# A change to a kernel

A Trainium2 kernel in raw Bass. Each change is traced through the code before it is run; then its result is given, and at the end why.

## The inputs

From the reference program:

~~~python
D_MODEL = 1024
BATCH = 1
SEQ = 512
DEPTH = 2
MEM_LEN = 256
EPS = 1e-6
SSM_HEADS = 16
SSM_HEAD_DIM = 64
D_SSM = SSM_HEADS * SSM_HEAD_DIM
SSM_GROUPS = 4
SSM_STATE = 128
SSM_CONV = 4
SSM_CHUNK = 128
CONV_CH = D_SSM + 2 * SSM_GROUPS * SSM_STATE
MLA_HEADS = 16
QK_NOPE = 64
QK_ROPE = 32
V_DIM = 64
Q_LORA = 384
KV_LORA = 256
D_ATTN = MLA_HEADS * V_DIM
ROPE_THETA = 10000.0
Q_BLOCK = 128
D_MIX = D_SSM + D_ATTN
_O1 = D_SSM
_O2 = _O1 + CONV_CH
_O3 = _O2 + SSM_HEADS
_O4 = _O3 + Q_LORA
_O5 = _O4 + KV_LORA
D_IN = _O5 + QK_ROPE
IN_SPLITS = (_O1, _O2, _O3, _O4, _O5)
MEM_HEADS = 4
MEM_HEAD_DIM = D_MODEL // MEM_HEADS
D_FF = 2816
FFN_CONV = 3
CTX_LEN = 256
GRID_W = 64
N_MIXERS = 3
HEAD_DIM = 64
N_HEADS = D_MODEL // HEAD_DIM
N_KV_HEADS = max(1, N_HEADS // 4)
NA_WIN_H = 8
NA_WIN_W = 16
NA_QCOLS = 16
NA_KCOLS = NA_QCOLS + NA_WIN_W
SWA_RADIUS = 128
D_FF_2 = ((8 * D_MODEL // 3 + 127) // 128) * 128
CONV_W = 3
RMS_EPS = 1e-6
NEG_INF = -1e30
def setup_inputs(seed=0):
    out = dict(first_inputs(seed))
    for name, value in second_inputs(seed + 1).items():
        if name != "x":
            out[name + "_2"] = value
    return out
def setup_inputs(seed=0):
    import zlib
    import numpy as np
    out = dict(_drawn_inputs(seed))
    spreads = {}
    factors = {'ssm_norm': 3.758,
     'q_norm': 4.401,
     'attn_out_norm': 3.351,
     'norm_mem_q': 8.0,
     'norm_mem_kv': 8.0,
     'norm_ffn': 3.464,
     'ffn_conv_b': 3.363,
     'g_attn_2': 8.0,
     'g_ffn_2': 6.501,
     'na_g_q_2': 8.0,
     'na_g_k_2': 8.0,
     'na_rpb_2': 6.698,
     'swa_g_q_2': 8.0,
     'swa_g_k_2': 8.0,
     'swa_sink_2': 8.0,
     'ffn_conv_b_2': 6.983}
    for name, (base, spread) in spreads.items():
        noise = np.random.default_rng([zlib.crc32(name.encode()), seed]).standard_normal(out[name].shape)
        drawn = base * np.exp(spread * noise) if base else spread * noise
        out[name] = jnp.asarray(drawn.astype(out[name].dtype))
    for name, factor in factors.items():
        out[name] = (out[name] * factor).astype(out[name].dtype)
    return out
~~~

## The kernel

This version passes the check below. Parts that the changes do not touch are left out, as marked.

~~~python
from contextlib import ExitStack
import numpy as np
import concourse.bass as bass
from concourse import mybir
F32 = mybir.dt.float32
F32R = mybir.dt.float32r
I32 = mybir.dt.int32
ALU = mybir.AluOpType
ACT = mybir.ActivationFunctionType
AX = mybir.AxisListType
P = 128
SEQ, CTX, DM = 512, 256, 1024
LAYERS = 2
KD = DM // P
# ... lines 15 to 18 left out
XBC = (SSM_HEADS * SSM_DIM + 2 * GROUPS * STATE) // P
# ... lines 20 to 22 left out
MLA_HEADS, PAIRS = 16, 8
MEM = 256
MEM_HEADS = 4
FF = 2816 // P
FTAPS = 3
HEADS, HD, KV_HEADS = 16, 64, 4
# ... lines 29 to 32 left out
TILE = 1024
# ... lines 34 to 59 left out
class Linear:
    def __init__(self, key, tile0, split0, chunk0, n_m, n_k):
        self.tile0, self.split0, self.chunk0, self.n_m, self.n_k = tile0, split0, chunk0, n_m, abs(n_k)
        self.split = key[0] not in WHOLE
        self.per_m = -(-n_k // 8) if n_k else 1
        self.tiles = n_m * self.per_m if n_k >= 0 else 2 * self.n_k // 2
        self.done = tile0 + self.tiles
        self.pairs = n_k < 0
        self.used, self.used0 = ("tile_used", split0) if self.split else ("raw_used", tile0)
def place_linears():
    at, tile, split, chunk = {}, 0, 0, 0
    for key, n_m, n_k in linears():
        lin = at[key] = Linear(key, tile, split, chunk, n_m, n_k)
# ... lines 73 to 76 left out
        lin.freed = chunk
    return at, tile
def columns():
# ... lines 80 to 100 left out
def build(nc, a_stream, a_x, a_mem, a_ctx, a_pos, a_cols, a_const, a_bias, a_mod, a_out):
    L, n_tiles = place_linears()
    COL, n_cols = columns()
    with ExitStack() as stack:
        place = {}
        def sb(name, shape, dt=F32):
            place[name] = nc.sbuf_base
            return stack.enter_context(nc.sbuf_tensor(name, shape, dt))
        def rounded(name, shape):
            return nc.alloc_sbuf_tensor_at(name + "_parts", shape, F32R, offset=place[name])
        def sem(name):
            return stack.enter_context(nc.semaphore(name))
# ... lines 113 to 117 left out
        ctx = sb("ctx", [P, KD, CTX])
        hc = sb("hc", [P, KD, CTX])
        sq = sb("sq", [P, 4, SEQ])
        conv = sb("conv", [P, 4, SEQ])
# ... lines 122 to 132 left out
        gain = sb("gain", [P, LAYERS, 2, KD, 2])
# ... lines 134 to 154 left out
        ps = stack.enter_context(nc.psum_tensor("ps", [P, 8, 512], F32))
# ... lines 156 to 205 left out
        rest_mq, rest_ffn, rest_ssm = chunks_at(0), chunks_at(FF * SEQ), chunks_at(4096)
# ... lines 207 to 209 left out
        rest_ctx = [lines_parts[:, k // 2, k % 2 * CTX:(k % 2 + 1) * CTX] for k in range(6)] + [last512[:, :CTX], last512[:, CTX:]]
# ... lines 211 to 221 left out
        S = {}
# ... lines 223 to 234 left out
        landed = [sem(f"landed{i}") for i in range(RING)]
        bias_in = [sem(f"bias_in{i}") for i in range(2)]
        mod_landed = [sem(f"mod_landed{i}") for i in range(MOD_TILES)]
        x_in = [sem(f"x_in{k}") for k in range(KD)]
# ... lines 239 to 259 stand in the diff
                self.sums = 1 + self.tail if columns else 0
                self.halves = halves
                self.turned = turned
                self.turned0 = sum(m.turned is not None for m in norms)
                self.counted = columns < 2
# ... lines 265 to 272 left out
            def split(self, k):
# ... lines 274 to 283 left out
            def ready(self, k):
                return [("normed", self.normed0 + k + 1)]
        def squares_act(act, nm, src, ready, chunks=None, before={}):
            for k in chunks or range(nm.n):
                if k in before:
                    before[k]()
                if k == 0:
                    wait(act, "norm_mm", nm.mm0)
                for name, value in ready(k):
                    wait(act, name, value)
                if k >= 4 and nm.adds:
                    act.wait_ge(S["sq_added"], nm.add0 + max(1, k - 4))
                elif k >= 4:
                    act.wait_ge(S["norm_mm"], nm.mm0 + k - 3)
                act.activation(sq[:, k % 4, :nm.w], src(k), ACT.Square).then_inc(S["sq_ready"], 1)
        def squares_pool(pool, nm, chunks=None):
            for k in chunks or range(1, nm.adds + 1):
                pool.wait_ge(S["sq_ready"], nm.sq0 + k + 1)
                if k == 1:
                    wait(pool, "rstd_ready", nm.i)
                else:
                    pool.wait_ge(S["sq_added"], nm.add0 + k - 1)
                pool.tensor_tensor(std[:, :nm.w], sq[:, 0, :nm.w] if k == 1 else std[:, :nm.w], sq[:, k % 4, :nm.w], ALU.add)\
                    .then_inc(S["sq_added"], 1)
        def norm_pe(pe, nm, only=None):
            wait(pe, "std_ready", nm.i)
# ... lines 310 to 326 left out
        def spread_pe(pe, nm):
            pe.wait_ge(S["rstd_ready"], nm.i + 1)
            for t in range(nm.w // P):
                mm = pe.matmul(ps[:, nm.turned, t * P:(t + 1) * P], nm.stats()[3][:, t:t + 1].to_broadcast([P, P]), ident, start=True, stop=True)
            mm.then_inc(S["spread"], 1)
        def root_act(act, nm):
            if nm.turned is None:
                act.wait_ge(S["norm_mm"], nm.mm0 + nm.sums)
            else:
                act.wait_ge(S["turned_sum"], nm.turned0 + 1)
            wait(act, "rstd_ready", nm.i)
            total, root, half_var, _ = nm.stats()
            act.activation(root, total, ACT.Sqrt, bias=col("eps"), scale=1.0 / nm.features).then_inc(S["std_ready"], 1)
            if nm.exact:
                act.activation(half_var, total, ACT.Identity, bias=col("half_eps"), scale=-0.5 / nm.features)\
                   .then_inc(S["var_ready"], 1)
        def inverse_dve(dve, nm, spread=True):
            total, t, half_var, r = nm.stats()
            if nm.turned is not None and nm.columns:
                dve.wait_ge(S["norm_mm"], nm.mm0 + nm.sums)
                n = QB * nm.columns
                dve.tensor_reduce(sum_t[:, 0:n], ps[:, nm.bank, 0:nm.sums * n].rearrange("p (n t) -> p t n", t=n), AX.X, ALU.add)                   .then_inc(S["turned_sum"], 1)
            dve.wait_ge(S["std_ready"], nm.i + 1)
            wait(dve, "normed", nm.normed0)
            dve.reciprocal(r, t).then_inc(S["newton" if nm.exact else "rstd_ready"], 1)
# ... lines 352 to 362 left out
            elif spread:
                dve.wait_ge(S["spread"], nm.turned0 + 1)
# ... lines 365 to 370 left out
        def scale_dve(dve, nm, src, gain_of, dst, chunks=None, ready=lambda k: ()):
            for k in chunks or range(nm.n):
                for name, value in ready(k):
                    wait(dve, name, value)
                dve.scalar_tensor_tensor(out=dst(k), in0=src(k), scalar=gain_of(k), in1=nm.rows(), op0=ALU.mult,
                                         op1=ALU.mult).then_inc(S["normed" if nm.counted else "final_done"], 1)
        def norm_dve(dve, nm, src, gain_of, dst, **kw):
# ... lines 378 to 387 stand in the diff
                dve.scalar_tensor_tensor(out=slot(nm, k), in0=src(k), scalar=gain_of(k), in1=nm.rows(), op0=ALU.mult,
                                         op1=ALU.mult).then_inc(S["normed"], 1)
            def leave(k):
                dve.wait_ge(S["half_ready"], nm.half0 + k + 1)
                to, top = rest(k), high(k).bitcast(F32)
# ... lines 393 to 399 left out
                ins.then_inc(S["rest_ready"], 1)
# ... lines 401 to 408 left out
        def high_act(act, nm, high, shift=None, moved=None, chunks=None):
            for k in chunks or range(nm.n):
                act.wait_ge(S["normed"], nm.normed0 + k + 1)
                to, of_ = high(k), slot(nm, k)
                if moved:
                    wait(act, "rest_ready", nm.half0 + k - 3)
                    act.activation(by_columns(moved(k), False), by_columns(of_, True), ACT.Identity, bias=shift(k))
                    act.activation(by_columns(to, False), by_columns(of_, True), ACT.Identity, bias=shift(k)).then_inc(S["half_ready"], 1)
                elif shift:
                    act.activation(to, of_, ACT.Identity, bias=shift(k)).then_inc(S["half_ready"], 1)
                else:
                    act.activation(to, of_, ACT.Copy).then_inc(S["half_ready"], 1)
# ... lines 421 to 452 left out
        def high(act, lin, i, c):
            high_first(act, lin, i, c)
            high_second(act, lin, i, c)
        def rest(eng, lin, i, c):
# ... lines 457 to 460 left out
            eng.wait_ge(S["h_half"], i * 4 + (lin.split0 + c + 1))
            wait(eng, "raw_half", i * 4 + (lin.split0 + c))
            eng.tensor_tensor(side_of(lin, i, c, 0, to), side_of(lin, i, c, 0, raw), side_of(lin, i, c, 0, top), ALU.subtract)\
               .then_inc(S["raw_half"], 1)
            eng.wait_ge(S["h_ready"], i * 4 + (lin.split0 + c + 1))
            wait(eng, "raw_used", i * 4 + t)
# ... lines 467 to 474 left out
        def rests(eng, lin, also=None):
            def step(i, js):
                for j in js:
                    rest(eng, lin, i, j + 2)
                    if also:
                        also(i, j)
# ... lines 481 to 484 left out
        def highs(act, lin, then={}):
# ... lines 486 to 490 left out
            pe.matmul(out, w_h, x_h, start=start, stop=False)
            pe.matmul(out, w_h, x_r, start=False, stop=False)
            return pe.matmul(out, w_r, x_h, start=False, stop=stop)
        def banks_of(lin, n_tok=4):
# ... lines 495 to 501 stand in the diff
            def chunk(i, j):
                first = isinstance(i, int) and i == 0 and j == 0
                if isinstance(i, int) and i * u + j < u:
                    if after and j in after:
                        wait(pe, "lin_free", after[j])
                else:
                    pe.wait_ge(S["lin_free"], lin.chunk0 + i * u + (j + 1 - u))
# ... lines 509 to 531 left out
            def step(i, js):
                for j in js:
                    chunk(i, j)
                    if hook and j > 0:
                        hook(i, j - 1)
# ... lines 537 to 543 stand in the diff
        def hooks(**at):
            def hook(i, j, u=4):
# ... lines 546 to 552 stand in the diff
                    high_first(eng, lin, i, j + 2)
                eng.wait_ge(S[lin.used], lin.used0 + i * (u * lin.per_m) + (j + 1) * lin.per_m)
                if half is high:
                    high_second(eng, lin, i, j + 2)
                elif half:
                    half(eng, lin, i, j + 2)
                op(i, j, i * u + j)
            if lin.n_m >= u:
# ... lines 561 to 567 stand in the diff
            per = TILE // width
            for t in range(lin.tiles):
                half, t_in = divmod(t, KD // per)
                if t_in == 0 and after is None:
                    wait(pe, "lin_free", lin.chunk0)
                slot_at = (lin.tile0 + t) % 2
                pe.wait_ge(S["raw_half"], lin.split0 + t + 1)
                for kk in range(per):
# ... lines 576 to 581 left out
                    for tok in range(n_tok):
                        x_h, x_r = lhs(k, tok)
                        at = bank + half * n_tok + tok
                        if k == 0 and after:
                            wait(pe, "lin_free", after.get(at, lin.chunk0))
# ... lines 587 to 595 left out
        def rows_act(act, lin, n_tok, width, dst, then={}, bank=0):
            per = KD * width // TILE
            for t in range(lin.tiles):
# ... lines 599 to 601 left out
                if t % per == per - 1:
                    act.wait_ge(S["tile_used"], lin.split0 + t + 1)
                    at = bank + t // per * n_tok
                    act.activation(dst(t // per), ps[:, at:at + n_tok, :width], ACT.Copy).then_inc(S["lin_free"], 1)
        class Pass:
            def __init__(self, n, u0, units):
                self.n, self.u0, self.units = n, u0, units
                self.scores, self.turned = (4 * 512, 5 * 512), (6 * 512, 7 * 512)
                self.prob, self.probT = prob, probT
# ... lines 611 to 620 left out
        def att_pe(pe, A, p, half, par, first, last, fill={}):
# ... lines 622 to 652 left out
            before = None if first else A.units(p - 1, half + par - 1, 1 - par)
# ... lines 654 to 671 left out
        def att_dve(dve, A, p, half, par, first, last, then={}):
# ... lines 673 to 701 left out
        def att_act(act, A, p, half, par, first, last, then={}):
# ... lines 703 to 729 left out
        def sums_dve(dve, A, p, n, bank, lower, at, evac, before):
            hs, sums = (slice(0, HD), slice(HD, P)) if lower else (slice(HD, P), slice(0, HD))
# ... lines 732 to 735 left out
        def out_dve(dve, inverses, bank, lower, width, dst, evac, order=lambda v, _: v):
# ... lines 737 to 753 left out
        def mla_pass(l):
            def units(p, half, par):
                out = []
                for a in range(2):
                    for b in range(QB):
                        w = (b + 1) * P
                        s = 2 * par + a
                        out.append(dict(
                            w=w, keys=[(0, w)], qk=[(qT[:, s, b * P:w], lambda lo, hi, s=s: kT[:, s, lo:hi])],
                            ready=[("q_evac", 2 * (l * PAIRS + p) + a + 1), ("k_evac", l * PAIRS + p + 1)],
# ... lines 764 to 798 left out
        def mla_pe(pe, l):
            A = mla_pass(l)
# ... lines 801 to 825 left out
        def mla_dve(dve, l):
            A = mla_pass(l)
# ... lines 828 to 830 left out
            def sums(p, n):
# ... lines 832 to 838 left out
                def then(n):
                    if n >= LAG:
                        sums(p, n - LAG)
                        if last:
                            for m in range(1, QB):
                                sums(p, m)
                    elif not first:
                        sums(p - 1, n - LAG + MLA_UNITS)
                    if n in (3, 4) and not last:
                        evac_q(p + 1, 1 - par, n - 3)
# ... lines 849 to 853 left out
        def mla_act(act, l):
            A = mla_pass(l)
# ... lines 856 to 877 left out
                    pool.tensor_tensor(std[:, :], h[:, p, :], h[:, p, :], ALU.mult).then_inc(S["sq_added"], 1)
# ... lines 879 to 882 left out
                    pool.tensor_tensor(std[:, :], std[:, :], sq[:, 0, :], ALU.add).then_inc(S["sq_added"], 1)
# ... lines 884 to 887 left out
        def rope_dve(dve):
# ... lines 889 to 892 left out
            step = [0]
# ... lines 894 to 904 left out
            src = ang
            for part in (p1, p2, p3):
                chain(dve.scalar_tensor_tensor(out=red, in0=turns, scalar=-part, in1=src, op0=ALU.mult, op1=ALU.add))
                src = red
# ... lines 909 to 1127 left out
        def xbc_act(act, l):
            def op(i, j, m):
# ... lines 1130 to 1133 left out
                act.wait_ge(S["lin_free"], L["xbc", l].chunk0 + m + 1)
                act.activation(xbc[:, m, :], conv[:, j, :], ACT.Silu).then_inc(S["xbc_ready"], 1)
# ... lines 1136 to 1139 left out
        CB_UPC = LAYERS * (XBC + 2 * FF) + 2 * FF
        TAPS_AT = {}
        at = 0
        for l in range(LAYERS):
            TAPS_AT["xbc", l] = at
            at += (TAPS - 2) * XBC
            TAPS_AT["up", l] = at
            at += (FTAPS - 2) * 2 * FF
# ... lines 1148 to 1154 stand in the diff
                for n, (w, shift) in enumerate(taps):
                    if n:
                        dve.wait_ge(S["conv_tap"], taps0 + m * inner + n)
                    if shift > 0:
                        to, of = conv[:, j, shift:width], ps[:, j, 0:width - shift]
                    else:
                        to, of = conv[:, j, 0:width + shift], ps[:, j, -shift:width]
                    dve.scalar_tensor_tensor(out=to, in0=of, scalar=w(m), in1=to, op0=ALU.mult, op1=ALU.add)\
# ... lines 1163 to 1171 stand in the diff
                act.activation(conv[:, j, :width], ps[:, j, :width], ACT.Identity, bias=col(key_b, m),
                               scale=col(key_w, m + base_tap * 2 * FF)).then_inc(S["conv_base"], 1)
                if j % 2:
                    act.wait_ge(S["lin_free"], lin.chunk0 + m)
                    act.activation(conv[:, j - 1, :width], conv[:, j - 1, :width], ACT.Silu).then_inc(S["silu_ready"], 1)
                if then:
# ... lines 1178 to 1185 stand in the diff
                    rest(pool, lin, i, 2 * q + 3)
                pool.wait_ge(S["silu_ready"], pair0 + i * 2 + (q + 1))
                pool.wait_ge(S["lin_free"], lin.chunk0 + i * 4 + (2 * q + 2))
                pool.tensor_tensor(glu[:, i * 2 + q, :width], conv[:, 2 * q, :width], conv[:, 2 * q + 1, :width], ALU.mult)\
# ... lines 1190 to 1199 stand in the diff
            at += L[key].tiles
        PAIRS_G = FF // 2
        def down_pe(pe, key, width, ready, hook={}):
            lin = L[key]
            for n in range(lin.tiles):
# ... lines 1205 to 1210 left out
                for m in range(4):
# ... lines 1212 to 1214 left out
                    for kk in range(2):
                        k = 2 * pair + kk
                        if k == 0 and half == 0:
                            wait(pe, "lin_free", lin.chunk0 - 3 + m)
# ... lines 1219 to 1224 left out
        def down_tiles(lin, eng, body, used=True):
            for n in range(lin.tiles):
                if used:
                    eng.wait_ge(S["tile_used"], lin.split0 + n + 1)
                body(n)
        def g_high_act(act, key, pair0, width, n):
            if n < L[key].tiles:
                pair, t = n % PAIRS_G, (L[key].tile0 + n) % 2
                act.wait_ge(S["glu_ready"], pair0 + 2 * pair + 2)
# ... lines 1234 to 1236 left out
        def split_input(eng, key, width, n):
            if n < L[key].tiles:
                pair, t = n % PAIRS_G, (L[key].tile0 + n) % 2
                eng.wait_ge(S["gh_ready"], D_AT[key] + n + 1)
                eng.tensor_tensor(g_rest[t][:, :, :width], glu[:, 2 * pair:2 * pair + 2, :width],
                                  g_high[t][:, :, :width].bitcast(F32), ALU.subtract).then_inc(S["g_ready"], 1)
        def down_act(act, key, pair0, width, then={}):
            lin = L[key]
            def body(n):
                high(act, lin, 0, n + 2)
                g_high_act(act, key, pair0, width, n + 2)
                if n in then:
                    then[n]()
            down_tiles(lin, act, body)
        def down_dve(dve, key, to, width, gate=None, then={}, split=False):
            lin = L[key]
            def add(half):
                for m in range(4 * half, 4 * half + 4):
# ... lines 1255 to 1259 left out
                    ins.then_inc(S["lin_free"], 1)
            def body(n):
                if split:
                    rest(dve, lin, 0, n + 2)
                else:
                    split_input(dve, key, width, n + 2)
                if n % PAIRS_G == PAIRS_G - 1:
                    dve.wait_ge(S["tile_used"], lin.split0 + n + 1)
                    add(n // PAIRS_G)
                if n in then:
                    then[n]()
# ... lines 1271 to 1273 left out
        def down_pool(pool, key, then={}, inputs=None):
            lin = L[key]
            def body(n):
                if inputs is None:
                    rest(pool, lin, 0, n + 2)
                else:
                    split_input(pool, key, inputs, n + 2)
                if n in then:
                    then[n]()
            down_tiles(lin, pool, body, False)
        def residual_dve(dve, lin, to, width, gate=None, then=None, half=None):
# ... lines 1285 to 1294 left out
        SH1, SC1, GT1, SH2, SC2, GT2 = (i * KD for i in range(6))
# ... lines 1296 to 1298 left out
        def mod_load(act, l, g, j):
            at = group_at(l, g)
            wait(act, "mod_step", at * STEPS + 4 * (j + 1) - STEPS)
            src = a_mod[l, g, j] if isinstance(g, int) else a_mod[l, bass.ds(g, 1), j].rearrange("g p n -> (g p) n")
# ... lines 1303 to 1343 left out
        def mod_up_pe(pe, l):
            def hook(i, j):
# ... lines 1346 to 1353 left out
            def then(i, j):
                mod_tile_dve(dve, l, i, j)
                if j == 3 and not (isinstance(i, int) and i == 0):
                    mod_add_dve(dve, l, i - 1)
            return then
        def mod_up_act(act, l):
            def then(i, j):
                if j > 0:
                    mod_load(act, l, i + 1, j - 1)
                elif not (isinstance(i, int) and i == 0):
                    mod_load(act, l, i, MOD_TILES - 1)
            return then
        def copy_act(act, lin, to, width, func=ACT.Copy, scale=1.0, then={}):
            def op(i, j, m):
                act.activation(to(m), ps[:, j, :width], func, scale=scale).then_inc(S["lin_free"], 1)
# ... lines 1369 to 1380 left out
        def out_pe(pe, l, hook={}):
            lin = L["out", l]
            wait(pe, "lin_free", lin.chunk0)
            for n in range(lin.tiles):
# ... lines 1385 to 1387 left out
                if m >= 4 and not scan:
                    pe.wait_ge(S["lin_free"], lin.chunk0 + m - 3)
# ... lines 1390 to 1405 left out
        def out_residual_dve(dve, l, to, then={}):
            lin = L["out", l]
            for n in range(lin.tiles):
                m, scan = out_tile(n)
                if scan:
                    dve.wait_ge(S["tile_used"], lin.split0 + n + 1)
                    dve.tensor_tensor(to[:, m, :], to[:, m, :], ps[:, m % 4, :], ALU.add).then_inc(S["lin_free"], 1)
# ... lines 1413 to 1444 left out
        for l in range(LAYERS):
            N.append(dict(mix=Norm(KD, SEQ, DM, True, bank=0, tail=4, turned=4), q=Norm(QL, SEQ, QL * P, True, halves=False),
                          kv=Norm(KVL, SEQ, KVL * P, True, bank=5, halves=False),
                          attn=Norm(KD, SEQ, DM, True, bank=6, pooled=True, halves=False), ssm=Norm(KD, SEQ, DM, True, tail=4),
                          mkv=Norm(KD, MEM, DM, True), mq=Norm(KD, SEQ, DM, True, bank=5, tail=4), ffn=Norm(KD, SEQ, DM, True, turned=4)))
# ... lines 1450 to 1456 stand in the diff
               .then_inc(S["cond_ready"], 1)
        def shift_of(l, t, v):
            return lambda k: mod[:, l, t + k, v:v + 1]
        QK_AT, at = {}, 0
# ... lines 1461 to 1463 left out
        def qk_pe(pe, key, rhs, width, ready=lambda k: (), also=None, after=None, midway=None, finish=True):
            q0 = QK_AT[key]
            def hook(i, j):
                m = i * 4 + j
                pe.wait_ge(S["qsq_ready"], q0 + m + 1)
                if not (isinstance(i, int) and q0 + m < 2):
                    pe.wait_ge(S["qvar_ready"], q0 + i * 4 + (j - 1))
                pe.matmul(ps[:, 4 + j % 2, :width], K("blocks"), sq[:, j, :width], start=True, stop=True).then_inc(S["qsq_mm"], 1)
                if also:
                    also(m)
            linear_pe(pe, L[key], rhs, width, ready, hook, midway, after, finish)
            return 4, lambda: hook((L[key].n_m - 1) // 4, (L[key].n_m - 1) % 4)
        def qk_act(act, key, width):
            q0 = QK_AT[key]
            def op(i, j, m):
                if not (isinstance(i, int) and i == 0):
                    act.wait_ge(S["qsq_mm"], q0 + i * 4 + (j - 3))
                act.activation(sq[:, j, :width], ps[:, j, :width], ACT.Square).then_inc(S["qsq_ready"], 1)
# ... lines 1482 to 1484 left out
        def qk_dve(dve, key, width, dst, gain_of, scaled, then=None, half=None):
            q0 = QK_AT[key]
            s, e = (1.0, HD * EPS) if scaled else (1.0 / HD, EPS)
            def op(i, j, m):
# ... lines 1489 to 1493 left out
                dve.scalar_tensor_tensor(out=dst(m), in0=ps[:, j, :width], scalar=gain_of, in1=rstd[:, :width], op0=ALU.mult,
                                         op1=ALU.mult).then_inc(S["lin_free"], 1)
# ... lines 1496 to 1502 left out
        class Duo:
            def __init__(self, u0, inv0, blocks, prob, probT, evac, ready, turn_ready):
                self.u0, self.inv0, self.blocks, self.evac = u0, inv0, blocks, evac
                self.prob, self.probT, self.ready, self.turn_ready = prob, probT, ready, turn_ready
                self.units = []
                for n, block in enumerate(blocks):
                    for heads in [(0, 1)] if block.w <= 512 else [(0,), (1,)]:
                        self.units.append(Unit(n, block, heads, len(self.units)))
# ... lines 1511 to 1516 left out
            def turned(self, n):
# ... lines 1518 to 1522 left out
        class Block:
            def __init__(self, p, kv, w, q, k, v, to, view=lambda t: t, add=()):
                self.p, self.kv, self.w, self.q, self.k, self.v, self.to, self.view, self.add = p, kv, w, q, k, v, to, view, add
        class Unit:
            def __init__(self, block, of_, heads, n):
                self.block, self.of, self.heads, self.n, self.w = block, of_, heads, n, of_.w
                self.step = 512 if len(heads) == 2 else 640
                self.c = slice(heads[0], heads[-1] + 1)
# ... lines 1531 to 1602 left out
        def na_blocks():
            out = []
            for p in range(PAIRS):
# ... lines 1606 to 1614 left out
                lat, con = {}, []
# ... lines 1616 to 1645 left out
        def na_dve(dve):
# ... lines 1647 to 1657 left out
            def inverse(v):
# ... lines 1659 to 1738 left out
        def swa_dve(dve):
            added = [0]
            def top(n):
# ... lines 1742 to 1749 left out
                dve.tensor_reduce(raw2[:, v, c], SWA.scores(n), AX.X, ALU.max, negate=True).then_inc(S["max_raw"], 1)
                dve.wait_ge(S["max_raw"], n + 1)
                dve.tensor_tensor(top2[:, v, c], raw2[:, v, c], nsink[:, at + c.start:at + c.stop], ALU.min).then_inc(S["nm_ready"], 1)
            def inverse(n):
# ... lines 1754 to 1799 left out
        def pair_of(high_of, rest_of):
            return lambda k: (high_of(k), rest_of(k))
# ... lines 1802 to 1806 left out
        X, H, HC, CX, MH = of(x), of(h), of(hc), of(ctx), of(m_h)
        HP, HCP = of(h_parts), of(hc_parts)
        moved = lambda k: sq[:, k % 4, :]
        rest_of = lambda parts: (lambda k: parts[k])
        MR = of(m_rest)
        def freed(lin):
            return lambda k: [("lin_free", lin.chunk0 + k + 1)]
        PAIR0 = {("up", 0): 0, ("up", 1): FF, ("up2", 0): 2 * FF, ("upc", 0): 3 * FF, ("up2", 1): 4 * FF}
        conv_taps = lambda l: [(lambda m, t=t: col(("conv_w", l), m + t * XBC), TAPS - 1 - t) for t in (2, 1, 0)]
        causal_taps = lambda l: [(lambda m, t=t: col(("fconv_w", l), m + t * 2 * FF), FTAPS - 1 - t) for t in (1, 0)]
# ... lines 1817 to 1822 stand in the diff
            for k in range(0, KD, 2):
                sp.dma_start(x[:, k, :], a_x[:, k, :]).then_inc(x_in[k], 16)
            for t in range(RING):
                sp.dma_start(ring[:, t, :], a_stream[t]).then_inc(landed[t], 16)
# ... lines 1827 to 1835 left out
        def _(pe):
            pe.wait_ge(S["const_in"], 16)
            for l in range(LAYERS):
# ... lines 1839 to 1854 left out
                pe.wait_ge(S["lin_free"], L["mq", l].freed)
# ... lines 1856 to 1860 left out
                hook = mod_down_pe(pe, l)
                if l == LAYERS - 1:
                    def context():
                        pe.wait_ge(S["lin_free"], L["down", l].chunk0 + 4)
# ... lines 1865 to 1870 left out
            for l in range(LAYERS):
                n = N2[l]
                v_w = 512 if l == 0 else KV_HEADS * HD
                if l == 0:
                    lat, con = rest_of(rest_na), rest_of(rest_na_ctx)
# ... lines 1876 to 1878 left out
                    sums = qk_pe(pe, ("qc", l), pair_of(HCP, con), CTX, after=banks_of(L["vc", l], CTX // P), finish=False)
                    sums = qk_pe(pe, ("kc", l), pair_of(HCP, con), CTX, after=banks_of(L["qc", l]), midway=sums, finish=False)
                    sums = qk_pe(pe, ("q", l), pair_of(HP, lat), SEQ, n["a"].split, after=banks_of(L["kc", l]), midway=sums, finish=False)
                    qk_pe(pe, ("k", l), pair_of(HP, lat), SEQ, after=banks_of(L["q", l]), midway=sums)
                    rows_pe(pe, L["v", l], tokens_of(HP, lat), QB, v_w, after=banks_of(L["k", l]))
                    na_pe(pe)
                    linear_pe(pe, L["o", l], pair_of(of(o_high), HP), SEQ, na_ready)
                    linear_pe(pe, L["oc", l], pair_of(of(oc_high), HCP), CTX, lambda k: [("o_rest", O_NA + 2 * k + 2)],
                              hook=hooks(c0=lambda: norm_pe(pe, n["f"])), after=banks_of(L["o", l]))
# ... lines 1888 to 1904 stand in the diff
                    rows_pe(pe, L["vc", l], tokens_of(HCP, con), CTX // P, v_w, after={4: L["kc", l].freed, 5: L["kc", l].freed}, bank=4)
                    swa_pe(pe)
                    linear_pe(pe, L["o", l], pair_of(of(o_high), HP), SEQ, lambda k: [("o_rest", O_SWA + k + 1)])
                    norm_pe(pe, n["f"])
# ... lines 1909 to 1912 left out
        def _(dve):
# ... lines 1914 to 1954 left out
            for l in range(LAYERS):
                n = N2[l]
                if l == 0:
                    def end(k):
                        if k == 0:
                            dve.wait_ge(S["spread"], n["a"].turned0 + 1)
# ... lines 1961 to 1971 left out
                    def normed(i, j):
                        split_dve(dve, n["f"], X, lambda k: gain[:, 0, 1, k, 0:1], HP, rest_of(rest_ffn), shift_of(l, SH2, 0),
                                  chunks=[i * 4 + j])
                    residual_dve(dve, L["oc", l], ctx, CTX, gate(l, GT1, 1), normed, rest)
                    taps_dve(dve, L["up2", l], CB_UP2[l], TAPS_AT["up2", l], SEQ, centred_taps(l))
# ... lines 1977 to 1987 stand in the diff
                        for r in range(PER_CHUNK):
                            rope2_dve(dve, m * PER_CHUNK + r)
                    qk_dve(dve, ("q", l), SEQ, lambda m: q2[:, m, :], col(("gq", l)), True)
                    qk_dve(dve, ("k", l), SEQ, lambda m: k2[:, m, 0:SEQ], col(("gk", l)), False)
# ... lines 1992 to 1998 left out
        def _(act):
# ... lines 2000 to 2004 left out
            def down_squares(nm, src, lin, at=12):
                return {at + k: lambda k=k: squares_act(act, nm, src, freed(lin), [k]) for k in range(4)}
            for l in range(LAYERS):
# ... lines 2008 to 2066 left out
                else:
                    def load_context():
                        act.wait_ge(S["mod_ready"], LAYERS * MOD_GROUPS)
                        act.dma_start(ctx[:, :, :], a_ctx).then_inc(S["ctx_in"], 16)
                    ac = N2[0]["ac"]
                    def context(*chunks):
# ... lines 2073 to 2081 left out
            for l in range(LAYERS):
# ... lines 2083 to 2087 left out
                if l == 0:
# ... lines 2089 to 2093 left out
                    act.wait_ge(S["rest_ready"], n["a"].half0 + KD)
# ... lines 2095 to 2104 left out
                    high_act(act, n["f"], HP, shift_of(l, SH2, 0), chunks=[KD - 1])
                    act.wait_ge(S["rest_ready"], n["f"].half0 + KD)
                    up_act(act, L["up2", l], ("f2conv_w", l), ("f2conv_b", l), 1, PAIR0["up2", l], SEQ, ("down2", l))
                    then = {2 + q: lambda q=q: squares_act(act, n["fc"], CX, freed(L["oc", l]), [2 * q, 2 * q + 1]) for q in range(4)}
# ... lines 2109 to 2123 stand in the diff
                else:
                    qk_act(act, ("q", l), SEQ)
                    qk_act(act, ("k", l), SEQ)
                    qk_act(act, ("kc", l), CTX)
# ... lines 2128 to 2141 left out
        def _(pool):
# ... lines 2143 to 2147 left out
            def na_first_bias(i, j):
                if (i, j) == (1, 0):
                    pool.wait_ge(S["lin_free"], L["k", 0].freed)
# ... lines 2151 to 2182 left out
            rests(pool, L["q", 0])
            rests(pool, L["k", 0])
            rests(pool, L["v", 0], na_first_bias)
            na_pool(pool)
# ... lines 2187 to 2195 stand in the diff
                for r in range(PER_CHUNK):
                    rope2_pool(pool, j * PER_CHUNK + r)
            rests(pool, L["kc", 1], rotate)
            rests(pool, L["v", 1])
# ... lines 2200 to 2205 left out
    nk, nm = k // P, m // P
# ... lines 2207 to 2212 left out
    width = min(512, m)
# ... lines 2214 to 2218 left out
def pack_stream(a):
# ... lines 2220 to 2224 left out
    half, rot = ROPE // 2, np.r_[ROPE // 2:ROPE, 0:ROPE // 2]
    d_ssm = SSM_HEADS * SSM_DIM
    for l in range(LAYERS):
# ... lines 2228 to 2247 left out
        halves = np.stack([tiles_of(d_att_rows), tiles_of(d_ssm_rows)]).reshape(2, 2, KD // 2, P, TILE)
# ... lines 2249 to 2254 left out
        put(("down", l), row_tiles_of(a["w_down"][l]))
    for l in range(LAYERS):
# ... lines 2257 to 2270 left out
        down = row_tiles_of(a["ffn_w_down_2"][l])
# ... lines 2272 to 2325 left out
    half = HD // 2
# ... lines 2327 to 2374 left out
~~~

## The check

Each version is built for the chip and then run in the instruction-level simulator with its race detector on. The run must end, and the outputs must be finite and agree with the reference within bounds. A version can fail by a data race, a semaphore race, a deadlock, NaN or inf, wrong values, a read of memory that it has not written, or a refusal by the build. The simulator fills memory that was never written with NaN and refuses most reads of bytes that still belong to an earlier tile.

## Change 1, to the kernel above

~~~diff
--- before.py
+++ after.py
@@ -239,21 +239,22 @@
         def wait(eng, name, value):
             if not isinstance(value, int) or value > 0:
                 eng.wait_ge(S[name] if isinstance(name, str) else name, value)
-        def repeat(eng, count, body, tail=False):
-            body(0)
+        def repeat(eng, count, body, tail=False, head=1):
+            for i in range(head if count > 2 else 1):
+                body(i)
             if count == 2:
                 body(1)
             elif count > 2:
-                with eng.Fori(1, count - tail) as i:
+                with eng.Fori(head, count - tail) as i:
                     body(i)
                 if tail:
                     body(count - 1)
         norms = []
         class Norm:
-            def __init__(self, n_chunks, width, features, exact=False, bank=4, pooled=False, tail=1, halves=True, turned=None, columns=1):
+            def __init__(self, n_chunks, width, features, exact=False, bank=4, pooled=False, tail=1, halves=True, turned=None, columns=1, slots=conv):
                 self.i = len(norms)
                 self.n, self.w, self.features, self.exact, self.bank = n_chunks, width, features, exact, bank
-                self.columns = columns
+                self.columns, self.slots = columns, slots
                 self.squares = 0 if not columns else n_chunks - 1 if pooled else n_chunks
                 self.adds = n_chunks if pooled else max(0, n_chunks - tail - 1) if columns else 0
                 self.tail = 0 if pooled else tail
@@ -378,10 +379,10 @@
             inverse_dve(dve, nm)
             scale_dve(dve, nm, src, gain_of, dst, **kw)
         def slot(nm, k):
-            return conv[:, k % 4, :nm.w]
-        def split_dve(dve, nm, src, gain_of, high, rest, shift=None, moved=None, chunks=None, before=None):
+            return nm.slots[:, k % 4, :nm.w]
+        def split_dve(dve, nm, src, gain_of, high, rest, shift=None, moved=None, chunks=None, before=None, inverse=True):
             chunks = chunks or range(nm.n)
-            if 0 in chunks and nm.columns:
+            if 0 in chunks and nm.columns and inverse:
                 inverse_dve(dve, nm)
             def scale(k):
                 wait(dve, "rest_ready", nm.half0 + k - 3)
@@ -495,7 +496,7 @@
             if lin.n_k:
                 return {m % steps(lin): lin.chunk0 + m + 1 for m in range(lin.n_m)}
             return {half * n_tok + tok: lin.chunk0 + half + 1 for half in range(lin.freed - lin.chunk0) for tok in range(n_tok)}
-        def linear_pe(pe, lin, rhs, width, ready=lambda k: (), hook=None, midway=None, after=None, finish=True):
+        def linear_pe(pe, lin, rhs, width, ready=lambda k: (), hook=None, midway=None, after=None, finish=True, head=1):
             u = steps(lin)
             if after is None:
                 wait(pe, "lin_free", lin.chunk0)
@@ -537,7 +538,7 @@
                     elif hook and not (isinstance(i, int) and i == 0):
                         hook(i - 1, u - 1)
             if lin.n_m >= u:
-                repeat(pe, lin.n_m // u, lambda i: step(i, range(u)))
+                repeat(pe, lin.n_m // u, lambda i: step(i, range(u)), head=head)
             step(lin.n_m // u, range(lin.n_m % u))
             if hook and finish:
                 hook((lin.n_m - 1) // u, (lin.n_m - 1) % u)
@@ -546,7 +547,7 @@
                 if isinstance(i, int) and f"c{i * u + j}" in at:
                     at[f"c{i * u + j}"]()
             return hook
-        def linear_each(eng, lin, op, half=None, tail=False):
+        def linear_each(eng, lin, op, half=None, tail=False, head=1):
             u = steps(lin)
             def chunk(i, j):
                 if half is high:
@@ -561,7 +562,7 @@
                 def step(i):
                     for j in range(u):
                         chunk(i, j)
-                repeat(eng, lin.n_m // u, step, tail)
+                repeat(eng, lin.n_m // u, step, tail, head)
             for j in range(lin.n_m % u):
                 chunk(lin.n_m // u, j)
         def rows_pe(pe, lin, lhs, n_tok, width, ready=lambda k: (), hook={}, after=None, bank=0):
@@ -1148,7 +1149,7 @@
         for key in (("up2", 0), ("upc", 0), ("up2", 1)):
             TAPS_AT[key] = at
             at += (FTAPS - 2) * 2 * FF
-        def taps_dve(dve, lin, base0, taps0, width, taps, then=None, half=None):
+        def taps_dve(dve, lin, base0, taps0, width, taps, then=None, half=None, head=1):
             inner = len(taps) - 1
             def op(i, j, m):
                 dve.wait_ge(S["conv_base"], base0 + m + 1)
@@ -1163,9 +1164,9 @@
                        .then_inc(S["conv_tap"] if n < inner else S["lin_free"], 1)
                 if then:
                     then(i, j)
-            linear_each(dve, lin, op, half, tail=half is not None)
+            linear_each(dve, lin, op, half, half is not None, head)
         UP_GROUPS = 2 * FF // 4
-        def up_act(act, lin, key_w, key_b, base_tap, pair0, width, down, then=None):
+        def up_act(act, lin, key_w, key_b, base_tap, pair0, width, down, then=None, head=1):
             def op(i, j, m):
                 if not (isinstance(i, int) and i == 0):
                     act.wait_ge(S["glu_ready"], pair0 + i * 2 + (j // 2 - 1))
@@ -1178,8 +1179,8 @@
                     then(i, j)
                 if isinstance(i, int) and i == UP_GROUPS - 1 and j < 2:
                     g_high_act(act, down, pair0, width, j)
-            linear_each(act, lin, op, high, tail=True)
-        def up_pool(pool, lin, pair0, width, down, split=True):
+            linear_each(act, lin, op, high, True, head)
+        def up_pool(pool, lin, pair0, width, down, split=True, then=None, head=1):
             def pair(i, q):
                 if split:
                     rest(pool, lin, i, 2 * q + 2)
@@ -1190,10 +1191,12 @@
                     .then_inc(S["glu_ready"], 1)
                 if isinstance(i, int) and i == UP_GROUPS - 1:
                     split_input(pool, down, width, q)
+                if then:
+                    then(i, q)
             def step(i):
                 pair(i, 0)
                 pair(i, 1)
-            repeat(pool, FF // 2, step, tail=True)
+            repeat(pool, FF // 2, step, True, head)
         D_AT, at = {}, 0
         for key in (("down", 0), ("down", 1), ("down2", 0), ("downc", 0), ("down2", 1)):
             D_AT[key] = at
@@ -1450,7 +1453,7 @@
         N2 = [dict(ac=Norm(KD, CTX, DM, bank=3))]
         final = Norm(KD, SEQ, DM, True, bank=3, tail=KD - 1, halves=False, turned=5, columns=2)
         N2[0].update(a=Norm(KD, SEQ, DM, turned=6, columns=0), f=Norm(KD, SEQ, DM), fc=Norm(KD, CTX, DM, bank=6))
-        N2.append(dict(a=Norm(KD, SEQ, DM, bank=6), ac=Norm(KD, CTX, DM, bank=6, tail=4), f=Norm(KD, SEQ, DM, turned=4)))
+        N2.append(dict(a=Norm(KD, SEQ, DM, bank=6, turned=4, slots=sq), ac=Norm(KD, CTX, DM, bank=6, tail=4), f=Norm(KD, SEQ, DM, turned=4)))
         def cond_act(act):
             act.wait_ge(S["cols_in"], 16)
             act.activation(cond[:, :, :], cols[:, COL["cond"]:COL["cond"] + 2 * KD].rearrange("p (k v) -> p k v", v=2), ACT.Silu)\
@@ -1817,6 +1820,39 @@
         centred_taps = lambda l: [(lambda m, t=t: col(("f2conv_w", l), m + t * 2 * FF), 1 - t) for t in (0, 2)]
         def gate(l, t, v):
             return lambda m: mod[:, l, t + m, v:v + 1] if isinstance(m, int) else mod[:, l, bass.ds(m + t, 1), v:v + 1]
+        NEXT, FIRST = 7, 12
+        def next_act(act, l):
+            nm = N2[1]["a"]
+            def then(i, j):
+                c = i * 4 + j if isinstance(i, int) else None
+                if c is None:
+                    return
+                if c < KD:
+                    squares_act(act, nm, X, freed(L["down2", l]), [c])
+                elif c == 10:
+                    root_act(act, nm)
+                elif c > FIRST and (c - FIRST) % 2 and (c - FIRST) // 2 < KD:
+                    high_act(act, nm, HP, shift_of(1, SH1, 0), chunks=[(c - FIRST) // 2])
+            return then
+        def next_dve(dve):
+            nm = N2[1]["a"]
+            def then(i, j):
+                c = i * 4 + j if isinstance(i, int) else None
+                if c == 10:
+                    inverse_dve(dve, nm, False)
+                elif c is not None and c >= FIRST and (c - FIRST) % 2 == 0 and (c - FIRST) // 2 < KD:
+                    if c == FIRST:
+                        dve.wait_ge(S["spread"], nm.turned0 + 1)
+                    split_dve(dve, nm, X, lambda k: gain[:, 1, 0, k, 0:1], HP, rest_of(rest_ffn), shift_of(1, SH1, 0),
+                              chunks=[(c - FIRST) // 2], inverse=False)
+            return then
+        def next_pool(pool):
+            nm = N2[1]["a"]
+            def then(i, q):
+                k = i * 2 + q if isinstance(i, int) else None
+                if k in (1, 2, 3):
+                    squares_pool(pool, nm, [2 * k - 1, 2 * k])
+            return then
         block = stack.enter_context(nc.Block())
         @block.sync
         def _(sp):
@@ -1888,17 +1924,16 @@
                     linear_pe(pe, L["up2", l], pair_of(HP, rest_of(rest_ffn)), SEQ, n["f"].split, after=banks_of(L["oc", l]))
                     down_pe(pe, ("down2", l), SEQ, lambda half: [("std_ready", n["fc"].i + 1)] if half else [],
                             {6: lambda: norm_pe(pe, n["fc"])})
-                    linear_pe(pe, L["upc", l], pair_of(HCP, rest_of(rest_ctx)), CTX, n["fc"].split)
-                    down_pe(pe, ("downc", l), CTX, lambda half: [("std_ready", N2[1]["a"].i + 1)] if half else [],
-                            {9: lambda: norm_pe(pe, N2[1]["a"])})
-                    pe.wait_ge(S["lin_free"], L["downc", l].freed)
-                    norm_pe(pe, N2[1]["ac"])
+                    linear_pe(pe, L["upc", l], pair_of(HCP, rest_of(rest_ctx)), CTX, n["fc"].split, head=NEXT,
+                              hook=hooks(c9=lambda: norm_pe(pe, N2[1]["a"]), c11=lambda: spread_pe(pe, N2[1]["a"])))
+                    down_pe(pe, ("downc", l), CTX, lambda half: N2[1]["a"].ready(KD - 1) if half else [])
                 else:
                     def rotate(m):
                         for r in range(PER_CHUNK):
                             rope2_pe(pe, m * PER_CHUNK + r)
                     lat, con = rest_of(rest_ffn), rest_of(rest_ctx)
-                    sums = qk_pe(pe, ("q", l), pair_of(HP, lat), SEQ, n["a"].split, finish=False)
+                    sums = qk_pe(pe, ("q", l), pair_of(HP, lat), SEQ, n["a"].split, after={m: L["downc", 0].chunk0 + 4 for m in range(4)},
+                                 midway=(6, lambda: norm_pe(pe, n["ac"])), finish=False)
                     sums = qk_pe(pe, ("k", l), pair_of(HP, lat), SEQ, after=banks_of(L["q", l]), midway=sums, finish=False)
                     qk_pe(pe, ("kc", l), pair_of(HCP, con), CTX, n["ac"].split, also=rotate, after=banks_of(L["k", l]), midway=sums)
                     rows_pe(pe, L["v", l], tokens_of(HP, lat), QB, v_w, after=banks_of(L["kc", l]))
@@ -1977,11 +2012,8 @@
                     down_dve(dve, ("down2", l), x, SEQ, gate(l, GT2, 0),
                              {9 + k: lambda k=k: split_dve(dve, n["fc"], CX, lambda k: gain[:, 0, 1, k, 1:2], HCP, rest_of(rest_ctx),
                                                            shift_of(l, SH2, 1), chunks=[k]) for k in range(KD)})
-                    taps_dve(dve, L["upc", l], CB_UPC, TAPS_AT["upc", l], CTX, centred_taps(l), half=rest)
-                    down_dve(dve, ("downc", l), ctx, CTX, gate(l, GT2, 1),
-                             {10 + k: lambda k=k: split_dve(dve, N2[1]["a"], X, lambda k: gain[:, 1, 0, k, 0:1], HP,
-                                                            rest_of(rest_ffn), shift_of(1, SH1, 0), chunks=[k])
-                              for k in range(KD)}, split=True)
+                    taps_dve(dve, L["upc", l], CB_UPC, TAPS_AT["upc", l], CTX, centred_taps(l), next_dve(dve), rest, NEXT)
+                    down_dve(dve, ("downc", l), ctx, CTX, gate(l, GT2, 1), split=True)
                     split_dve(dve, N2[1]["ac"], CX, lambda k: gain[:, 1, 0, k, 1:2], HCP, rest_of(rest_ctx), shift_of(1, SH1, 1))
                 else:
                     def rotate(m):
@@ -2109,15 +2141,10 @@
                     then[7] = lambda: root_act(act, n["fc"])
                     then.update({9 + k: lambda k=k: high_act(act, n["fc"], HCP, shift_of(l, SH2, 1), chunks=[k]) for k in range(KD)})
                     down_act(act, ("down2", l), PAIR0["up2", l], SEQ, then)
-                    up_act(act, L["upc", l], ("f2conv_w", l), ("f2conv_b", l), 1, PAIR0["upc", l], CTX, ("downc", l))
-                    def latents(k):
-                        high_act(act, N2[1]["a"], HP, shift_of(1, SH1, 0), chunks=[k])
-                    then = {k: lambda k=k: squares_act(act, N2[1]["a"], X, freed(L["down2", l]), [k]) for k in range(KD)}
-                    then[9] = lambda: root_act(act, N2[1]["a"])
-                    context = down_squares(N2[1]["ac"], CX, L["downc", l])
-                    for k in range(KD):
-                        then[10 + k] = lambda k=k: (latents(k), context.get(10 + k, lambda: None)())
-                    down_act(act, ("downc", l), PAIR0["upc", l], CTX, then)
+                    up_act(act, L["upc", l], ("f2conv_w", l), ("f2conv_b", l), 1, PAIR0["upc", l], CTX, ("downc", l),
+                           next_act(act, l), NEXT)
+                    act.wait_ge(S["rest_ready"], N2[1]["a"].half0 + KD)
+                    down_act(act, ("downc", l), PAIR0["upc", l], CTX, down_squares(N2[1]["ac"], CX, L["downc", l]))
                     squares_act(act, N2[1]["ac"], CX, freed(L["downc", l]), range(4, KD))
                     root_act(act, N2[1]["ac"])
                     high_act(act, N2[1]["ac"], HCP, shift_of(1, SH1, 1))
@@ -2187,9 +2214,8 @@
             heads_output(0, U_NA + PAIRS * NA_UNITS)
             up_pool(pool, L["up2", 0], PAIR0["up2", 0], SEQ, ("down2", 0))
             down_pool(pool, ("down2", 0), {3 + q: lambda q=q: squares_pool(pool, N2[0]["fc"], [2 * q + 1, 2 * q + 2]) for q in range(3)})
-            up_pool(pool, L["upc", 0], PAIR0["upc", 0], CTX, ("downc", 0), split=False)
-            down_pool(pool, ("downc", 0), {**{k: lambda k=k: squares_pool(pool, N2[1]["a"], [k]) for k in range(1, N2[1]["a"].adds + 1)},
-                                           16: lambda: squares_pool(pool, N2[1]["ac"])}, inputs=CTX)
+            up_pool(pool, L["upc", 0], PAIR0["upc", 0], CTX, ("downc", 0), split=False, then=next_pool(pool), head=NEXT)
+            down_pool(pool, ("downc", 0), {16: lambda: squares_pool(pool, N2[1]["ac"])}, inputs=CTX)
             rests(pool, L["q", 1])
             rests(pool, L["k", 1])
             def rotate(i, j):
~~~

### Trace

1. Hunks in order.
 - `repeat` gains `head`: peels `head` trips when count > 2. `Norm` gains `slots=conv`; `slot` returns `nm.slots`.
 - `split_dve` gains `inverse`. `linear_pe`, `linear_each`, `taps_dve`, `up_act`, `up_pool` pass `head`; `up_pool` gains `then`.
 - `N2[1]["a"]` becomes `turned=4, slots=sq`, bank 6.
 - New `next_act`, `next_dve`, `next_pool` move the layer-1 latent norm from `downc` into `upc`.
 - PE: `upc` gets hooks c9 (`norm_pe`) and c11 (`spread_pe`); `downc` waits `ready(KD - 1)` for half 1; `norm_pe(ac)` becomes a midway of q, which gets an explicit `after`.
 - DVE, Act and Pool call sites follow; Act adds a wait on `rest_ready`.

2. Loop arithmetic. `upc` has n_m = 2*22 = 44, u = 4, so 11 trips. With head 7 the trips 0..6 are Python ints, Fori(7, 11 - tail), and trip 10 as tail. Pool: `FF // 2` = 11, the same. PE has no tail: Fori(7, 11). Int chunks reach c = 27. Act's last high is c = 12 + 15 = 27, k = 7; DVE's is c = 26, k = 7. The tail trip 10 has c = 40..43: (40-12)//2 = 14, not below 8, and 41..43 give 14 or 15. No repeat. Act c < 8 covers k 0..7. The counts close.

3. `step` under PE: hook(i-1, u-1) runs when i is not int 0. In the first Fori trip i is symbolic, so `hook(i - 1, 3)` is symbolic and `hooks` skips it; c9 and c11 are c = 2*4+1 and 2*4+3. c11 is hook(2,3), called in trip 3 as i = 3, int. Both fire once. `hook` tests `isinstance(i, int)`, so they are not repeated.

4. Norm fields. a: KD = 8, tail 1, not pooled: squares 8, adds = 8-1-1 = 6, sums = 1 + 1 = 2. Pool's `next_pool`: k = 1, 2, 3 give adds [1,2],[3,4],[5,6]: all six. k = 1 is i = 0, q = 1; k = 3 is i = 1, q = 1. `turned0` counts earlier norms with turned not None; it is computed in construction order, so later norms (f of layer 1) shift by one consistently. Is `N2[1]["a"]` used in order? N2[0]'s a, final and others precede in program use or not: `final` is constructed before N2[1] with turned=5, and by its bank and the first-half layout it ends the first program; a then f of layer 1 follow. Order holds.

5. Does adding `turned` change `norm_pe`? Its body is left out, lines 310 to 326. `inverse_dve` reduces `ps[:, nm.bank, 0:nm.sums * n]` with n = QB*columns into `sum_t`; with sums 2 the layout is 8 columns in bank 6. The sum bank 6 and spread bank 4 lie outside `upc`'s banks 0..3 (`ps[:, j, 0:width]`, j 0..3). Previous users of banks 4..7: `down2` uses four banks (m % 4); whether 0..3 or 4..7 is on unprinted lines. fc's bank was 6 while `down2` ran with norm_pe(fc) at tile 6, so bank 6 is clear of `down2`. For bank 4: `rows()` read by DVE in scale. The DVE finishes `down2`'s adds before `upc` evacuations, and spread at c11 follows DVE's `rstd_ready`, in DVE order after `down2`. Semaphore closure for bank 4.

6. Deadlock around root and inverse. Act, at c = 10, waits `turned_sum`, incremented by DVE in `inverse_dve` at its c = 10. DVE reaches that after its taps for chunk 10, which need Act's `conv_base` for 10; Act increments that before its `then`. DVE then waits `norm_mm` from PE's c9 hook. The hook for c9 runs after PE chunk 10 is issued. PE's chunk 10 waits `lin_free` chunk0 + 7 (10+1-4), met. `norm_pe` waits sq_ready (Act c ≤ 7), sq_added (Pool pair k = 3). Pool pair k = 3 needs chunks 6, 7 silu and `lin_free` for 7, Act silu for chunk 7 precedes c = 7's square. Square at Act c = 7: needs `sq_added` nm.add0 + max(1, 3) = 3. Pool adds 3 and 4 occur at pair 2, chunk 5. Square 4 at Act c = 4 needs sq_added 1, from pair 1, chunk 3; pair 1 needs silu for chunks 2, 3, at Act c = 3. Square 5 at c = 5 needs add 1; 6 at c = 6 needs 2; 7 needs 3, from pair 2 after silu at c = 5. Adds [1,2] at pair 1 need squares 1 and 2, done by c = 2. Adds 3, 4 need square 4 at c = 4. Fine. Adds 5, 6 at pair 3 need square 6. Fine.

7. Act's up op also waits `glu_ready` pair0 + 2i + (j//2 - 1) and, for odd j, `lin_free` chunk0 + m. At c = 10, Act blocks in `root_act` on DVE c = 10, which needs PE's hook after PE chunk 10. PE chunk 10's weights need Act's `high_second` for j+2, issued earlier: high for tile 10 at chunk 8. Pool does not split in `upc`; DVE does, with `half=rest`, chunk 8 too. `used` for chunk 10 precedes op, so PE chunk 10 is already done. PE's c9 hook needs no later Act work. Closed: no cycle.

8. Inverse then spread: `inverse_dve(..., False)` waits `std_ready` from Act, emits `rstd_ready`. PE c11 hook runs after chunk 12? As u = 4, hook(2,3) occurs in trip 3 after or before chunk(3,0). `j > 0` false, so the elif applies after `chunk(i, 0)`. PE chunk 12 needs `lin_free` of chunk 8 and weights of tile 12, split by Act and DVE at chunk 10, before `op` of 10. DVE at c = 12 waits `spread`, after its taps for 12; PE's hook waits `rstd_ready`, met at DVE c = 10. No cycle.

9. `wait(dve, "normed", normed0)` and the std buffer: Pool accumulates in `std[:, :w]`, gated by `wait(pool, "rstd_ready", nm.i)`. One rstd per norm. `root` for a turned norm comes from `nm.stats()`, unprinted. Does Pool's overwrite of std race with fc's readers? It is guarded by `rstd_ready` nm.i; fc precedes a in `i`? N2[0] order: ac (i), final, a, f, fc, then N2[1] a. Yes.

10. Slots in `sq`. DVE `scale` writes sq[:, k%4] at c ≥ 12. Readers of sq squares: PE ones-matmuls (via norm_mm total, waited in `inverse_dve`) and Pool adds (sq_added 6, consumed by PE before its last sum). Good. sq slot reuse: scale k waits rest_ready half0 + k - 3; rest reads slot, as does Act's high; `leave` waits `half_ready` first. Then `ac` squares write sq on Act: Act added `act.wait_ge(S["rest_ready"], N2[1]["a"].half0 + KD)`, which closes DVE's last read. Act's own high reads precede on the queue and are covered by `half_ready`, which `leave` waited on.

11. Does anyone else use sq in `upc`/`downc`? `conv` is used by taps, hence the move to `sq`. HP and rest_ffn as targets: HP is free once `up2` is done. rest_ffn includes `chunks_at(FF * SEQ)`, a region placed after glu's FF*SEQ elements, so it does not overlap glu of CTX width. `up2` finished reading both before `down2`; PE order plus DVE's waits on `down2` evacuation close it. g_high and g_rest of `downc` formerly coexisted with HP writes in `downc`. rest_ctx, used by `upc` as its rhs, now lives with rest_ffn: `lines_parts` and `last512` against `chunks_at`; previously rest_ffn was written during `downc`, after `upc`'s rhs was consumed. Is the overlap possible? In layer 1, `lat, con = rest_of(rest_ffn), rest_of(rest_ctx)` are live together for q, k and kc, so they are disjoint. HP and HCP likewise.

12. x readiness: squares wait `freed(L["down2", l])`, lin_free of each add. `split_dve` reads x on DVE itself, after its adds; self ordering comes through `norm_mm`, which follows from squares that waited. gain and mod are constant.

13. Removed: PE wait on `L["downc"].freed` before `norm_pe(ac)`. norm_pe(ac) is now midway at chunk 6 of q, on bank 6 with tail 4. Bank 6 during q: `qk_pe`'s hook writes banks `4 + j % 2`, 4 and 5. Bank 6 was last read by DVE's reduce for a, before `downc`, unless `downc` accumulates in banks 4..7. `after={m: downc.chunk0 + 4}` for q's banks 0..3 suggests `downc` uses 0..3 with half 0 evacuated at +4; yet half 1 would use 4..7: `wait(pe, "lin_free", lin.chunk0 - 3 + m)` and `ready=half` (the `ready(KD - 1)` wait on half 1) indicate half 1 must wait for the norm's banks, so half 1 is in 4..7. Then `after` at +4 lets q start over banks 0..3 while half 1 is still being evacuated from 4..7.

14. Does q's qk hook on banks 4, 5 then overwrite half 1 before DVE adds it? The hook waits `qsq_ready`, from Act's `qk_act` in layer 1. Act first runs `squares_act(ac, freed(downc), range(4, KD))`, which wait lin_free chunk0 + 8, covering all half-1 adds. So banks 4..7 are released before qsq_ready. norm_pe(ac) waits sq_ready for its squares likewise: the final square waits on chunk 8, but the first sum matmul? With tail 4, adds = 8-4-1 = 3: the first accumulating matmul uses either std after sq_added 3 or squares 4.., order unprinted. Pool adds need squares 1..3, gated by lin_free chunk0 + 4 only; bank 6 is m = 6, freed at +7. If the std sum matmul goes first after sq_added 3, it could write bank 6 before DVE has added m = 6. But norm_pe runs at midway 6, after PE issued q's chunks up to 5 or 6, whose chunks 4+ wait lin_free chunk0(q) + 1, incremented by DVE's qk_dve after all of downc's adds, in program order and by a cumulative count. Thus bank 6 is free: lin_free above q.chunk0 needs all eight `downc` adds.

15. But this raises a deadlock question. q's chunks 0..3 freed by `qk_dve`, in DVE program order after `split_dve(N2[1]["ac"])`, whose `inverse_dve` needs `std_ready` of ac, from `root_act` waiting `norm_mm` from norm_pe(ac). norm_pe(ac) sits at midway=(6, ...). q is linear with n_m = 8 (16*64/128). The meaning of the 6 in `midway` is on lines 509 to 531, left out; elsewhere `sums = qk_pe(...)` returns `(4, lambda: hook(last))` and goes to the next linear as midway.

16. If 6 were a chunk index, PE chunk 4 would wait `lin_free` q.chunk0 + 1, needing qk_dve chunk 0, after split_dve(ac), needing norm_pe(ac) at chunk 6: a cycle. But with a returned 4, the previous key's last hook would run at chunk 4, or at the k-step 4 of chunk 0. For k after q: chunk 0 of k waits `after` bank 0 = q.chunk0 + 5; chunk 3 waits q.chunk0 + 8, the last q chunk freed, which needs its qsq_mm from that last hook. So a midway at chunk 4 would already deadlock in the passing kernel at chunk 3. Hence 4 is a contraction step inside chunk 0, and 6 is the seventh k-step of q's chunk 0. Step 14's reliance on chunks 4+ is therefore wrong.

17. Correction to 14: norm_pe(ac) runs within q's chunk 0, held only by `after` (+4) and its own waits. `norm_pe` opens with `wait(pe, "std_ready", nm.i)`, satisfied by a's root. Half 1 banks: the key is whether `downc` half 1 sits in bank 6. Down's loop `for m in range(4)` with `lin_free, chunk0 - 3 + m` on half 0 only (`k == 0 and half == 0`) shows half 1 takes banks without waiting for half 0's adds, so half 1 has separate banks 4..7, as the `ready(half)` gate also shows. Old code explicitly waited `downc.freed` here; that wait is removed.

18. What remains: sum into bank 6 against DVE's add of m = 6 reading `ps` bank 6. If the matmul order takes square 0/std sum first: sq_added 3 depends on squares 1..3, needing +4. Pool's `squares_pool(ac)` is at n = 16 of `downc`, DVE adds half 1 after tile 21 (`PAIRS_G` = 11). Act's squares 0..3 at n = 12..15. So Pool's sums end well before half 1 completes; a start=True matmul on the Pool sum could issue as soon as PE is through half 1 plus q's k-steps 0..5. DVE needs four adds of 256 columns, while PE runs 18 matmuls of 512 columns. Order would be by time only, unless the matmuls begin with a tail square (waits on sq_ready up to k = 7). Square 4 waits only +5; bank 6's add is +7. Of the waits on squares, only one for the squares of k ≥ 6 before the first matmul would order it. The `norm_pe` order is unprinted.

19. However, q's k-steps: `n["a"].split` readiness, and weight tiles of q: for q's first two tiles rest on DVE (down's lookahead `rest(dve, lin, 0, n + 2)` at n = 20, 21; Pool's `rests(pool, L["q", 1])` starts at the third) and high on Act via down's lookahead `high(act, lin, 0, n + 2)` at n = 20, 21. Neither waits on DVE's half-1 adds: down_dve's `split=True` runs `rest(dve, lin, 0, n+2)` for n = 21 before `add(1)`. So nothing there orders bank 6.

20. Weighing. Loops, counts, sq slots and the spread close. The exposed place is `norm_pe(ac)` in bank 6 without `downc.freed`: the printed lines supply no certain order unless the left-out body first waits for late squares. Against that, `down_squares` and the removed wait look considered, and old `norm_pe(fc)` at tile 6 of `down2` used bank 6 in half 0, consistent with half 1 in 4..7. `norm_pe` may wait on late squares: adds reduce k = 0..3 and the tail squares 4..7 could be summed before or after the sum; unknown. The forecast leans to a PSUM race on bank 6, a PE write against DVE's add, with a pass still open.

Verdict before the run: it fails with a data race (chance of passing: 48 in 100).

### Result

The version failed with a data race.

~~~text
PsumBankConflict: PSUM bank conflict (core 0): DVE READ(ps) and the earlier PE WRITE(ps) both use PSUM bank 6, partitions 0-31, and nothing orders them: the earlier instruction is PE instruction #14367 and engine DVE is only synchronized with PE instructions through #14348.
Prior Instruction I-13476 :  PE Matmult wait:S[sq_added]>=87 out=[dt.float32@ps_set+3072:[[4096, 128], [1, 256]]] in=[dt.float32@lines_set+2048:[[2560, 128], [1, 256]], dt.float32@const_set+128:[[1920, 128], [1, 128]]] start_tensor_calc=True stop_tensor_calc=False tile_size=(128, 128) tile_position=(0, 0)  update:S[norm_mm]++1
Current Instruction I-21237 : DVE TensorScalarPtr out=[dt.float32@ctx_set+1536:[[2048, 128], [1, 256]]] in=[dt.float32@ps_set+3072:[[4096, 128], [1, 256]], dt.float32@mod_set+93:[[192, 128], [1, 1]], dt.float32@ctx_set+1536:[[2048, 128], [1, 256]]] op0=AluOpType.mult reverse0=False op1=AluOpType.add reverse1=False apply_transpose=False is_tensor_scalar_addr=False is_scalar_tensor_tensor=True is_tensor_tensor_scan=False negate_second_output=False  update:S[lin_free]++1
~~~

## Trying a fix

Step 18 found it: the matmul waiting only on `sq_added` >= 87 writes bank 6 (`ps_set+3072` = 6·512), while DVE's `downc` add m = 6 (`ctx_set+1536` = 6·256) still reads it. The removed wait on `L["downc", 0].freed` must precede this `norm_pe`.

~~~diff
--- before.py
+++ after.py
@@ -1934,5 +1934,5 @@
                     lat, con = rest_of(rest_ffn), rest_of(rest_ctx)
                     sums = qk_pe(pe, ("q", l), pair_of(HP, lat), SEQ, n["a"].split, after={m: L["downc", 0].chunk0 + 4 for m in range(4)},
-                                 midway=(6, lambda: norm_pe(pe, n["ac"])), finish=False)
+                                 midway=(6, lambda: (pe.wait_ge(S["lin_free"], L["downc", 0].freed), norm_pe(pe, n["ac"]))), finish=False)
                     sums = qk_pe(pe, ("k", l), pair_of(HP, lat), SEQ, after=banks_of(L["q", l]), midway=sums, finish=False)
                     qk_pe(pe, ("kc", l), pair_of(HCP, con), CTX, n["ac"].split, also=rotate, after=banks_of(L["k", l]), midway=sums)
~~~

All eight `downc` adds now precede the first sum matmul, so bank 6 is free. A new deadlock is unlikely: the tail squares that `norm_pe` sums already wait for those adds, and the adds need only `downc` tiles that PE has finished before q. The remaining risk is a second fault hidden behind this one, in q's start over banks 0 to 3 or the move of `slots` to `sq`; steps 10 and 14 give grounds against it. Chance of passing: 85 in 100.

The patched version passed the check.

The run confirms that the added wait removes the race and brings no deadlock in the simulator; the patched version was not run on a chip. It cures the fault. Bank 6 needs +7, the wait asks +8, which square 7 needs anyway; only the add of m = 7 is waited for beyond what bank 6 needs. q's `after` at +4 stays. "need only `downc` tiles" is false: at n = 21 `rest` for n + 2, a tile of q that Act must have split first, precedes `add(1)`. Step 14 argues for banks 4 to 7, not 0 to 3.

## Why change 1 failed

Before the change, `pe.wait_ge(S["lin_free"], L["downc", l].freed)` stood before the context norm and kept its sums behind all eight adds. The rule comes from the message and the Trainium skill's PSUM page: two engines on one bank and quadrant need a semaphore, and the hardware does not arbitrate. A chip is exposed to a lost sum, or to a collision if the accesses overlap (not run).

The trace in hindsight. The forecast was right, by the true cause: steps 17 and 18 decided it. Step 5 is false: "`down2` uses four banks (m % 4)" and "bank 6 is clear of `down2`". The `down_pe` half 1 uses banks 4 to 7, as `downc`'s m = 6 in bank 6 shows. Step 14 is false: "Thus bank 6 is free"; steps 16 and 17 withdrew its basis. Recounted: 3 Pool adds, +5 for square 4, +7 for m = 6, 18 matmuls; all hold. Step 18's open order is settled: the matmul waiting on `sq_added` carries the start flag. Step 16's reading of 6 as a k-step rests on left-out `midway` code; it fits the gap from #14348 to #14367, 18 matmuls and this one, and the patched version's pass. Step 20's "look considered" was a guess.

To carry over. When a change moves a matmul group earlier and drops a wait on `lin_free`, name the last reader of its PSUM bank and compare that reader's increment with the value implied by the waits that remain before the group's first matmul: here the reader needs +7 and those waits imply +4. A later wait in the group, such as square 7's +8, does not protect the first write.
